# A change to a kernel

A Trainium2 kernel in raw Bass for eight cores. Each change is traced through the code before it is run; then its result is given, and at the end why.

## The inputs

From the reference program:

~~~python
D_MODEL = 1024
BATCH = 8
SEQ = 2048
DEPTH = 2
HEAD_DIM = 64
HEADS_PER_GROUP = 4
DILATION_PATTERNS = ((128, 1), (512, 4), (2048, 16))
N_DIL_GROUPS = len(DILATION_PATTERNS)
N_ATTN_HEADS = N_DIL_GROUPS * HEADS_PER_GROUP
ATTN_WIDTH = N_ATTN_HEADS * HEAD_DIM
ATTN_OUT_WIDTH = HEADS_PER_GROUP * HEAD_DIM
POOL_WINDOWS = (2, 4, 8, 16)
POOL_GROUP_WIDTH = 128
POOL_WIDTH = len(POOL_WINDOWS) * POOL_GROUP_WIDTH
N_BRANCHES = 2
IN_WIDTH = 3 * ATTN_WIDTH + POOL_WIDTH + N_BRANCHES * D_MODEL
N_BUCKETS = 32
MAX_DISTANCE = 1024
N_EXPERT_GROUPS = 8
EXPERTS_PER_GROUP = 8
N_EXPERTS = N_EXPERT_GROUPS * EXPERTS_PER_GROUP
TOP_K_IN_GROUP = 2
D_EXPERT = 512
MOE_BLOCK = 128
EPS = 1e-6
NEG_INF = -1e30
def setup_inputs(seed: int = 0) -> dict:
    key = jax.random.key(seed)
    ks = jax.random.split(key, 16)
    f32 = jnp.float32
    nrm = lambda k, shape, fan_in: jax.random.normal(k, shape, f32) * (fan_in ** -0.5)
    return {
        "x": jax.random.normal(ks[0], (BATCH, SEQ, D_MODEL), f32),
        "rel_bias": jax.random.normal(ks[1], (N_BUCKETS, N_ATTN_HEADS), f32) * 0.3,
        "norm_mix_g": 1.0 + 0.02 * jax.random.normal(ks[2], (DEPTH, D_MODEL), f32),
        "w_in": nrm(ks[3], (DEPTH, D_MODEL, IN_WIDTH), D_MODEL),
        "pool_w": nrm(ks[4], (DEPTH, len(POOL_WINDOWS), POOL_GROUP_WIDTH, POOL_GROUP_WIDTH), POOL_GROUP_WIDTH),
        "pool_scale": 1.0 + 0.1 * jax.random.normal(ks[5], (DEPTH, POOL_WIDTH), f32),
        "w_proj_attn": nrm(ks[6], (DEPTH, ATTN_OUT_WIDTH, D_MODEL), ATTN_OUT_WIDTH),
        "w_proj_pool": nrm(ks[7], (DEPTH, POOL_WIDTH, D_MODEL), POOL_WIDTH),
        "w_out": nrm(ks[8], (DEPTH, D_MODEL, D_MODEL), D_MODEL),
        "norm_ffn_g": 1.0 + 0.02 * jax.random.normal(ks[9], (DEPTH, D_MODEL), f32),
        "w_router_group": nrm(ks[10], (DEPTH, D_MODEL, N_EXPERT_GROUPS), D_MODEL),
        "w_router_expert": nrm(ks[11], (DEPTH, N_EXPERT_GROUPS, D_MODEL, EXPERTS_PER_GROUP), D_MODEL),
        "w_gate_e": nrm(ks[12], (DEPTH, N_EXPERTS, D_MODEL, D_EXPERT), D_MODEL),
        "w_up_e": nrm(ks[13], (DEPTH, N_EXPERTS, D_MODEL, D_EXPERT), D_MODEL),
        "w_down_e": nrm(ks[14], (DEPTH, N_EXPERTS, D_EXPERT, D_MODEL), D_EXPERT),
        "norm_final_g": 1.0 + 0.02 * jax.random.normal(ks[15], (D_MODEL,), f32),
    }
~~~

## The kernel

This version passes the check below. Parts that the changes do not touch are left out, as marked.

~~~python
import math
import numpy as np
import concourse.bass as bass
import concourse.mybir as mybir
from concourse.bass_utils import run_bass_kernel_spmd
F32 = mybir.dt.float32
BF16 = mybir.dt.bfloat16
I32 = mybir.dt.int32
ALU = mybir.AluOpType
AF = mybir.ActivationFunctionType
AX = mybir.AxisListType
S_ = 2048
D = 1024
NT = 16
# ... lines 15 to 26 stand in the diff
def tok_slice(dil, sub, blk):
    st = sub + dil * 128 * blk
# ... lines 29 to 41 left out
        for step in range(1, NATT + 1):
# ... lines 43 to 48 left out
def build():
# ... lines 50 to 56 left out
    w_out_d = dt("w_out", [2, D, D])
    wr_d = dt("wr", [2, D, 72])
    wg_d = dt("w_gate_e", [2, 64, D, 512])
    wu_d = dt("w_up_e", [2, 64, D, 512])
    wd_d = dt("w_down_e", [2, 64, 512, D])
    gvec_d = dt("gvec", [128, 5, D])
# ... lines 63 to 70 stand in the diff
        if name not in sems:
            sems[name] = nc.alloc_semaphore(name)
        return sems[name]
    base = (nc.sbuf_base + 63) // 64 * 64
    def at(name, shape, d, off):
        return nc.alloc_sbuf_tensor_at(name, shape, d, offset=base + off)
    h = at("h", [128, NT, D], F32, 0)
# ... lines 78 to 90 stand in the diff
    A0 = P0 + 49152
    wh = [at("wh%d" % i, [128, 8, 3, 128], BF16, A0 + 6144 * i) for i in range(2)]
    qA0 = [at("qA0_%d" % i, [128, S_], BF16, A0 + 12288 + 4096 * i) for i in range(2)]
    q0B = [at("q0B_%d" % i, [128, S_], BF16, A0 + 20480 + 4096 * i) for i in range(2)]
    kAB = [at("kAB%d" % i, [128, S_], BF16, A0 + 28672 + 4096 * i) for i in range(2)]
# ... lines 96 to 106 left out
    wpa = at("wpa", [128, 4, D], BF16, Q0)
    wpp = at("wpp", [128, 4, D], BF16, Q0 + 8192)
    wo = at("wo", [128, 8, D], BF16, Q0 + 16384)
    wgt = [at("wgt%d" % i, [128, 8, 2, 128], BF16, Q0 + 32768 + 4096 * i) for i in range(2)]
    g0 = at("g0", [128, 512], F32, Q0 + 40960)
    g1 = at("g1", [128, 512], F32, Q0 + 43008)
# ... lines 113 to 146 stand in the diff
    Tb = [Bx[i][:].bitcast(BF16).rearrange("p (c n) -> p c n", c=8) for i in range(2)]
    sc_banks = [B[2], B[3], Bx[0]]
    pv_banks = [B[4], B[5], Bx[1]]
    ident = cf[:, C_ID:C_ID + 128]
    tri = cf[:, C_TRI:C_TRI + 128]
    ones = cf[:, C_ONE:C_ONE + 128]
    sel65 = cf[:, C_SEL:C_SEL + 64]
    iota64 = cf[:, C_IOTA:C_IOTA + 64]
    xtk = lambda tt: xnT[:, tt // 2, (tt % 2) * 1024:(tt % 2) * 1024 + 1024]
    sA = lambda j: smA[:, j, :]
    bc = lambda ap2, n: ap2.unsqueeze(2).to_broadcast([128, NT, n])
    order = list(attn_order())
# ... lines 159 to 166 stand in the diff
    def phase_end(eng, me):
        phase_no[me] += 1
# ... lines 169 to 173 left out
        for tt in range(NT):
# ... lines 175 to 180 left out
    def pe_attn(e, l):
        n_pp = 0
        e.wait_ge(sem("attn_clear"), 7 * (l + 1))
        for kind, a, b in order:
# ... lines 185 to 211 left out
            else:
                hd, u = a, b
                _, sub, blk, kts = units[u]
# ... lines 215 to 253 left out
        for k, what in enumerate(POOL_ORDER):
# ... lines 255 to 268 left out
    def pe_gate(e, l):
        for nm in ("wpa", "wpp", "wo"):
            e.wait_ge(sem(nm), 16 * (l + 1))
        for tb in range(4):
            tsl = slice(tb * 512, (tb + 1) * 512)
            for dc in range(8):
                it = tb * 8 + dc
                G = l * 32 + it
# ... lines 277 to 295 left out
                if dc > 0:
                    e.wait_ge(sem("gate_s1"), G)
# ... lines 298 to 301 left out
            for i in range(8):
                ti, nh = i // 2, i % 2
# ... lines 304 to 317 left out
    def pe_router(e, l):
        e.wait_ge(sem("wr"), 16 * (l + 1))
        for tt in range(NT):
            e.wait_ge(sem("xf"), l * NT + tt + 1)
            for half in range(2):
                if tt >= 2:
                    e.wait_ge(sem("xfT_act" if half == 0 else "xfT_dve"), l * NT + tt - 1)
                bk = 2 + 2 * (tt % 2) + half
                for c4 in range(4):
                    c = half * 4 + c4
                    t = e.transpose(out=B[bk][:, c4 * 128:(c4 + 1) * 128], in_=xf2[tt % 2][:, c * 128:(c + 1) * 128],
                                    identity=ident)
                t.then_inc(sem("xf_tp"), 1)
            if tt > 0:
# ... lines 332 to 337 stand in the diff
                o = B[half][:, t8 * 64:(t8 + 1) * 64]
# ... lines 339 to 395 stand in the diff
        for l in range(2):
            pe_norm(e, l)
# ... lines 398 to 410 left out
    def act_stats(e, n):
        for tt in range(NT):
            if n == 0:
                e.wait_ge(sem("h_in%d" % tt), 16)
            if tt >= 2:
                e.wait_ge(sem("ssq"), n * NT + tt - 1)
            e.activation(out=junk[tt % 2][:], in_=h[:, tt, :], func=AF.Square,
                         accum_out=ssq[:, tt:tt + 1]).then_inc(sem("ssq"), 1)
        e.wait_ge(sem("var"), n + 1)
        e.activation(out=rstd[:], in_=rstd[:], func=AF.Sqrt).then_inc(sem("root"), 1)
    def act_norm(e, l):
        for tt in range(0, NT, 2):
            e.wait_ge(sem("xn_tp"), l * NT + tt + 1)
            e.copy(out=xnT[:, :, tt * 128:(tt + 1) * 128], in_=Tb[0]).then_inc(sem("xnT_act"), 1)
    def act_attn(e, l):
        e.wait_ge(sem("attn_clear"), 7 * (l + 1))
        n_pp = 0
        for kind, a, b in order:
            if kind == "proj":
# ... lines 430 to 432 left out
                if i < 4:
# ... lines 434 to 436 left out
                    e.activation(out=q0B[p % 2][64:128, tsl], in_=pp[64:128, :], func=AF.Copy,
                                 scale=0.125).then_inc(sem("q_out"), 1)
# ... lines 439 to 447 left out
    def act_denom(e, l):
        for i in range(16):
# ... lines 450 to 454 left out
            e.activation(out=rec[0:64, :], in_=rec[0:64, :], func=AF.Exp, scale=-1.0).then_inc(sem("rec"), 1)
    def act_pool(e, l):
        e.wait_ge(sem("u_clear"), 2 * (l + 1))
        e.wait_ge(sem("pscale"), 16)
        for k, what in enumerate(POOL_ORDER):
# ... lines 460 to 462 left out
            for tb in range(4):
# ... lines 464 to 466 left out
                else:
                    t = e.activation(out=mixedT[:, g, tb * 512:(tb + 1) * 512], in_=B[tb][:], func=AF.Copy,
                                     scale=pscale[:, l * 4 + g:l * 4 + g + 1])
                t.then_inc(sem("pool_out"), 1)
    def act_gate(e, l):
        for it in range(32):
            G = l * 32 + it
            e.wait_ge(sem("gate_g0"), G + 1)
            if it > 0:
                e.wait_ge(sem("gate_t1"), G)
            e.activation(out=g0[:], in_=B[2][:], func=AF.Sigmoid).then_inc(sem("gate_s0"), 1)
            e.wait_ge(sem("gate_g1"), G + 1)
            if it > 0:
                e.wait_ge(sem("gate_t2"), G)
            e.activation(out=g1[:], in_=B[3][:], func=AF.Sigmoid).then_inc(sem("gate_s1"), 1)
    def act_router(e, l):
        for tt in range(NT):
# ... lines 484 to 486 left out
            e.copy(out=xfT2[tt % 2][:, 0:4, :],
                   in_=B[2 + 2 * (tt % 2)][:].rearrange("p (a b) -> p a b", a=4)).then_inc(sem("xfT_act"), 1)
        e.wait_ge(sem("t8"), l + 1)
# ... lines 490 to 519 stand in the diff
            act_norm(e, l)
            phase_end(e, "act")
# ... lines 522 to 530 left out
            act_router(e, l)
            phase_end(e, "act")
# ... lines 533 to 538 stand in the diff
        return t.then_inc(sem("dve"), 1)
    def after_step(e):
        e.wait_ge(sem("dve"), steps[0])
    def dve_rstd(e, n):
        e.wait_ge(sem("ssq"), (n + 1) * NT)
        e.tensor_scalar(out=rstd[:], in0=ssq[:], scalar1=1.0 / D, scalar2=1e-6, op0=ALU.mult,
                        op1=ALU.add).then_inc(sem("var"), 1)
        e.wait_ge(sem("root"), n + 1)
        step(e.reciprocal(out=rstd[:], in_=rstd[:]))
        after_step(e)
        e.wait_ge(sem("gv"), 16 * (n + 1))
# ... lines 550 to 552 left out
    def dve_norm(e, l):
        for tt in range(NT):
# ... lines 555 to 557 left out
            if tt % 2 == 1:
                e.wait_ge(sem("xn_tp"), l * NT + tt + 1)
                e.tensor_copy(out=xnT[:, :, tt * 128:(tt + 1) * 128], in_=Tb[1]).then_inc(sem("xnT_dve"), 1)
    def dve_attn(e, l):
        e.wait_ge(sem("attn_clear"), 7 * (l + 1))
        n_pp = 0
        for kind, a, b in order:
# ... lines 565 to 577 left out
            else:
                hd, u = a, b
                _, sub, blk, kts = units[u]
# ... lines 581 to 614 left out
    def dve_gate(e, l):
        for tb in range(4):
            for dc in range(8):
                it = tb * 8 + dc
                G = l * 32 + it
                e.wait_ge(sem("gate_pa"), G + 1)
                e.wait_ge(sem("gate_s0"), G + 1)
                e.tensor_tensor(out=t1[:], in0=g0[:], in1=B[0][:], op=ALU.mult).then_inc(sem("gate_t1"), 1)
                e.wait_ge(sem("gate_pb"), G + 1)
                e.wait_ge(sem("gate_s1"), G + 1)
                e.tensor_tensor(out=t2[:], in0=g1[:], in1=B[1][:], op=ALU.mult).then_inc(sem("gate_t2"), 1)
                e.wait_ge(sem("gate_t2"), G + 1)
                if dc == 0 and tb > 0:
                    e.wait_ge(sem("wo_mm"), l * 32 + tb * 8)
                e.tensor_tensor(out=yT[:, dc, :], in0=t1[:], in1=t2[:], op=ALU.add).then_inc(sem("gate_y"), 1)
                e.wait_ge(sem("gate_y"), G + 1)
            for i in range(8):
                tt, nsl = tb * 4 + i // 2, slice(i % 2 * 512, (i % 2 + 1) * 512)
                e.wait_ge(sem("wo_mm"), l * 32 + tb * 8 + i + 1)
                e.tensor_tensor(out=h[:, tt, nsl], in0=h[:, tt, nsl], in1=B[i % 4][:], op=ALU.add).then_inc(sem("resid"), 1)
    def dve_logits(e, l, tt):
        e.wait_ge(sem("logit"), l * NT + tt + 1)
        e.tensor_copy(out=lgA[:, tt, :], in_=B[tt % 2][:, 0:72]).then_inc(sem("logit_out"), 1)
    def dve_router(e, l):
        T = NT
        for tt in range(NT):
            if tt >= 2:
                e.wait_ge(sem("xf_tp"), 2 * (l * NT + tt - 1))
                e.wait_ge(sem("xtok"), l * NT + tt - 1)
            dve_norm_tile(e, tt, xf2[tt % 2][:]).then_inc(sem("xf"), 1)
# ... lines 645 to 647 left out
            e.tensor_copy(out=xfT2[tt % 2][:, 4:8, :],
                          in_=B[3 + 2 * (tt % 2)][:].rearrange("p (a b) -> p a b", a=4)).then_inc(sem("xfT_dve"), 1)
            if tt > 0:
# ... lines 651 to 656 stand in the diff
        e.tensor_tensor(out=t8A[:], in0=lgA[:, :, 0:8], in1=bc(sA(0), 8), op=ALU.subtract).then_inc(sem("t8"), 1)
        e.wait_ge(sem("t8_exp"), l + 1)
        step(e.tensor_reduce(out=sA(2), in_=t8A[:], axis=AX.X, op=ALU.add))
        after_step(e)
        step(e.reciprocal(out=sA(3), in_=sA(2)))
        step(e.tensor_scalar(out=t8A[:], in0=ohgA[:], scalar1=-1.0, scalar2=1e9, op0=ALU.add, op1=ALU.mult))
        after_step(e)
        step(e.tensor_tensor(out=emA[:].rearrange("p t (g e) -> p t g e", g=8),
                             in0=lgA[:, :, 8:72].rearrange("p t (g e) -> p t g e", g=8),
                             in1=t8A[:].unsqueeze(3).to_broadcast([128, T, 8, 8]), op=ALU.add))
        after_step(e)
        step(e.tensor_reduce(out=sA(4), in_=emA[:], axis=AX.X, op=ALU.max))
        after_step(e)
        step(e.tensor_tensor(out=oh1A[:], in0=emA[:], in1=bc(sA(4), 64), op=ALU.is_equal))
        after_step(e)
        step(e.scalar_tensor_tensor(out=em2A[:], in0=oh1A[:], scalar=-1e9, in1=emA[:], op0=ALU.mult, op1=ALU.add))
        after_step(e)
        step(e.tensor_reduce(out=sA(5), in_=em2A[:], axis=AX.X, op=ALU.max))
        after_step(e)
        step(e.tensor_tensor(out=oh2A[:], in0=em2A[:], in1=bc(sA(5), 64), op=ALU.is_equal))
        e.tensor_tensor(out=sA(6), in0=sA(5), in1=sA(4), op=ALU.subtract).then_inc(sem("gap"), 1)
        e.wait_ge(sem("gap_exp"), l + 1)
        step(e.tensor_scalar(out=sA(8), in0=sA(7), scalar1=1.0, scalar2=None, op0=ALU.add))
        after_step(e)
        step(e.reciprocal(out=sA(9), in_=sA(8)))
        after_step(e)
        step(e.tensor_tensor(out=sA(10), in0=sA(9), in1=sA(3), op=ALU.mult))
# ... lines 684 to 744 stand in the diff
        for l in range(2):
# ... lines 746 to 762 left out
        for tt in range(NT):
# ... lines 764 to 783 left out
    def pool_gate(e, l):
# ... lines 785 to 788 left out
        for it in range(32):
            dc = it % 8
            if it >= 2:
                e.wait_ge(sem("gate_g1"), l * 32 + it - 1)
# ... lines 793 to 849 stand in the diff
            pool_pool(e, l)
# ... lines 851 to 857 left out
    def sp_gv(e, n):
        e.dma_start(out=gv[:], in_=gvec_d[:, n, :]).then_inc(sem("gv"), 16)
    def sp_program(e):
        e.dma_start(out=cf[:], in_=cf_d).then_inc(sem("cf"), 16)
        e.dma_start(out=pscale[:], in_=pscale_d).then_inc(sem("pscale"), 16)
        for tt in range(NT):
            e.dma_start(out=h[:, tt, :], in_=x_d[tt * 128:(tt + 1) * 128, :]).then_inc(sem("h_in%d" % tt), 16)
        for l in range(2):
# ... lines 866 to 896 stand in the diff
            e.wait_ge(sem("ob"), tt + 1)
# ... lines 898 to 916 left out
def _host_consts(rel_bias):
    kk = np.arange(128)[:, None]
# ... lines 919 to 928 left out
    cf = np.zeros((128, C_N), np.float32)
# ... lines 930 to 933 left out
    for g, w in enumerate(POOLW):
        e = np.ones(16, np.float32)
        for i in range(8):
            cnt = min(i + w - w // 2, S_) - max(i - w // 2, 0)
            e[i] = w / cnt
            ii = S_ - 8 + i
            cnt = min(ii + w - w // 2, S_) - max(ii - w // 2, 0)
# ... lines 941 to 946 stand in the diff
           w_router_group, w_router_expert, w_gate_e, w_up_e, w_down_e, norm_final_g, _cores=8):
    f = lambda a: np.ascontiguousarray(np.asarray(a, dtype=np.float32))
    x = f(x)
    rel_bias = f(rel_bias)
    biasT, cf = _host_consts(rel_bias)
    gvec = np.stack([f(norm_mix_g)[0], f(norm_ffn_g)[0], f(norm_mix_g)[1], f(norm_ffn_g)[1], f(norm_final_g)], 0)
    gvec = np.ascontiguousarray(np.broadcast_to(gvec[None], (128, 5, D)))
    pscale = np.ascontiguousarray(f(pool_scale).reshape(2, 4, 128).transpose(2, 0, 1).reshape(128, 8))
    wre = f(w_router_expert).transpose(0, 2, 1, 3).reshape(2, D, 64)
    wr = np.ascontiguousarray(np.concatenate([f(w_router_group), wre], axis=2))
# ... lines 957 to 971 left out
~~~

## The check

Each version is built for the chip and then run in the instruction-level simulator with its race detector on. The run must end, and the outputs must be finite and agree with the reference within bounds. A version can fail by a data race, a semaphore race, a deadlock, NaN or inf, wrong values, a read of memory that it has not written, or a refusal by the build. The simulator fills memory that was never written with NaN and refuses most reads of bytes that still belong to an earlier tile.

## Change 1, to the kernel above

~~~diff
--- before.py
+++ after.py
@@ -15,12 +15,15 @@
 INW = 4864
 CAPG = 384
 CAPE = 128
+NOV = 31
+NCOL = 96
 NEGM = -30000.0
 GROUPS = ((1, 0), (4, 1), (16, 2))
 POOLW = (2, 4, 8, 16)
 C_ID, C_TRI, C_ONE, C_IOTA, C_EDGE, C_SEL = 0, 128, 256, 384, 768, 832
-C_N = 896
-NSLOT, NPRE = 8, 4
+C_ID2, C_P2, C_I2K = 896, 928, 929
+C_N = 993
+NSLOT, NPRE = 9, 4
 NPROJ, NATT = 24, 32
 def bias_index(h, ty):
     return h * 3 + ty if h < 8 else 24 + (h - 8)
@@ -63,8 +66,8 @@
     pscale_d = dt("pscale", [128, 8])
     bias_d = dt("biasT", [128, 28, 128])
     cf_d = dt("cf32", [128, C_N])
-    xg_d = dt("xg_scr", [64 * CAPE, D], BF16, kind="Internal")
-    yg_d = dt("yg_scr", [64 * CAPE, D], BF16, kind="Internal")
+    xt_d = dt("xt_scr", [S_, D], BF16, kind="Internal")
+    y2_d = dt("y2_scr", [2 * S_, D], BF16, kind="Internal")
     out_d = dt("out", [S_, D], kind="ExternalOutput")
     sems = {}
     def sem(name):
@@ -78,13 +81,13 @@
     xnT = at("xnT", [128, 8, S_], BF16, 65536)
     biasT = at("biasT_s", [128, 28, 128], BF16, 98304)
     cf = at("cf", [128, C_N], F32, 105472)
-    gv = at("gv", [128, D], F32, 109056)
-    pscale = at("pscale_s", [128, 8], F32, 113152)
-    identb = at("identb", [128, 128], BF16, 113216)
-    ssq = at("ssq", [128, NT], F32, 113472)
-    rstd = at("rstd", [128, NT], F32, 113536)
-    P0 = 115712
-    junk = [at("junk0", [128, D], BF16, 113600), at("junk1", [128, D], BF16, P0 + 95040)]
+    gv = at("gv", [128, D], F32, 109504)
+    pscale = at("pscale_s", [128, 8], F32, 113600)
+    identb = at("identb", [128, 128], BF16, 113664)
+    ssq = at("ssq", [128, NT], F32, 113920)
+    rstd = at("rstd", [128, NT], F32, 113984)
+    P0 = 116096
+    junk = [at("junk0", [128, D], BF16, 114048), at("junk1", [128, D], BF16, P0 + 94656)]
     xnb = [at("xnb%d" % i, [128, D], BF16, P0 + 2048 * i) for i in range(2)]
     oT = at("oT", [128, 4, S_], BF16, P0)
     accO = at("accO", [128, 4, S_], F32, P0 + 16384)
@@ -113,34 +116,58 @@
     t1 = at("t1", [128, 512], F32, Q0 + 45056)
     t2 = at("t2", [128, 512], F32, Q0 + 47104)
     yT = at("yT", [128, 8, 512], BF16, Q0 + 49152)
-    desti = at("desti", [128, NT, 2], I32, P0)
-    cwt = at("cwt", [128, NT, 2], F32, P0 + 128)
-    wslot = [at("ws%d" % i, [128, 4096], BF16, P0 + 256 + 8192 * i) for i in range(NSLOT)]
-    R0 = P0 + 256 + 8192 * NPRE
-    destf = at("destf", [128, NT, 2], F32, R0)
-    wr = at("wr_s", [128, 8, 72], F32, R0 + 128)
-    xf2 = [at("xf%d" % i, [128, D], F32, R0 + 2432 + 4096 * i) for i in range(2)]
-    xfT2 = [at("xfT%d" % i, [128, 8, 128], F32, R0 + 10624 + 4096 * i) for i in range(2)]
-    lgA = at("lgA", [128, NT, 72], F32, R0 + 18816)
-    ohgA = at("ohgA", [128, NT, 8], F32, R0 + 23424)
-    t8A = at("t8A", [128, NT, 8], F32, R0 + 23936)
-    R1 = R0 + 24448
-    emA = at("emA", [128, NT, 64], F32, R1)
-    em2A = at("em2A", [128, NT, 64], F32, R1 + 4096)
-    oh1A = at("oh1A", [128, NT, 64], F32, R1 + 8192)
-    oh2A = at("oh2A", [128, NT, 64], F32, R1 + 12288)
-    ohEA = at("ohEA", [128, NT, 64], F32, R1 + 16384)
-    t64A = at("t64A", [128, NT, 64], F32, R1 + 20480)
-    csA = at("csA", [128, NT, 64], F32, R1 + 24576)
-    rankA = at("rankA", [128, NT, 64], F32, R1 + 28672)
-    smA = at("smA", [128, 16, NT], F32, R1 + 32768)
-    E0 = P0 + 256 + 8192 * NSLOT
-    xe = [at("xe%d" % i, [128, D], BF16, E0 + 2048 * i) for i in range(2)]
-    xeT = [at("xeT%d" % i, [128, 8, 128], BF16, E0 + 4096 + 2048 * i) for i in range(2)]
-    sil = [at("sil%d" % i, [128, 512], F32, E0 + 8192 + 2048 * i) for i in range(2)]
-    hw = [at("hw%d" % i, [128, 512], BF16, E0 + 12288 + 1024 * i) for i in range(2)]
-    ye = [at("ye%d" % i, [128, D], BF16, E0 + 14336 + 2048 * i) for i in range(2)]
-    gy = [at("gy%d" % i, [128, D], BF16, E0 + 18432 + 2048 * i) for i in range(3)]
+    xix = at("xix", [128, NCOL], I32, P0)
+    yix = at("yix", [128, NCOL], I32, P0 + 384)
+    cws = at("cws", [128, NCOL], F32, P0 + 768)
+    wix = at("wix", [128, 32], I32, P0 + 1152)
+    wslot = [at("ws%d" % i, [128, 4096], BF16, P0 + 1536 + 8192 * i if i < 8 else 65536) for i in range(NSLOT)]
+    wov = [at("wov%d" % i, [128, 4096], BF16, 73728 + 8192 * i) for i in range(3)]
+    XE0 = P0 + 1536 + 8192 * NPRE
+    R0 = XE0 + 8192
+    wr = at("wr_s", [128, 8, 72], F32, R0)
+    XF0 = R0 + 2304
+    xf2 = [at("xf%d" % i, [128, D], F32, XF0 + 4096 * i) for i in range(2)]
+    xfT2 = [at("xfT%d" % i, [128, 8, 128], F32, XF0 + 8192 + 4096 * i) for i in range(2)]
+    emA = at("emA", [128, NT, 64], F32, XF0)
+    em2A = at("em2A", [128, NT, 64], F32, XF0 + 4096)
+    t64A = at("t64A", [128, NT, 64], F32, XF0 + 8192)
+    csA = at("csA", [128, NT, 64], F32, XF0 + 12288)
+    ohr = [at("ohr%d" % k, [128, NT, 128], F32, XF0 + 8192 * k) for k in range(2)]
+    lgA = at("lgA", [128, NT, 72], F32, XF0 + 16384)
+    ohgA = at("ohgA", [128, NT, 8], F32, XF0 + 20992)
+    t8A = at("t8A", [128, NT, 8], F32, XF0 + 21504)
+    R1 = XF0 + 22016
+    oh1A = at("oh1A", [128, NT, 64], F32, R1)
+    oh2A = at("oh2A", [128, NT, 64], F32, R1 + 4096)
+    ohEA = at("ohEA", [128, NT, 64], F32, R1 + 8192)
+    val = [at("val%d" % k, [128, NT, 2, NCOL], F32, R1 + 12288 * k) for k in range(2)]
+    ovc = at("ovc", [128, 32, 64], F32, R1 + 12288)
+    R2 = R1 + 24576
+    smA = at("smA", [128, 12, NT], F32, R2)
+    code = at("code", [128, 2, NT], F32, R2 + 768)
+    codei = at("codei", [128, 2 * NT], I32, R2 + 896)
+    ri = at("ri", [128, 2 * NT], I32, R2 + 1024)
+    qi = at("qi", [128, 2 * NT], I32, R2 + 1152)
+    ei = at("ei", [128, 2 * NT], I32, R2 + 1280)
+    oi = at("oi", [128, 2 * NT], I32, R2 + 1408)
+    rf = at("rf", [128, 2 * NT], F32, R2 + 1536)
+    colf = at("colf", [128, 2 * NT], F32, R2 + 1664)
+    tmp32 = [at("tmp32_%d" % i, [128, 32], F32, R2 + 1792 + 128 * i) for i in range(3)]
+    cnti = at("cnti", [128, 64], I32, R2 + 2176)
+    nov = at("nov", [128, 64], F32, R2 + 2432)
+    ovend = at("ovend", [128, 64], F32, R2 + 2688)
+    tab = at("tab", [128, 64], F32, R2 + 2944)
+    zero64 = at("zero64", [128, 64], F32, R2 + 3200)
+    t96 = at("t96", [128, NCOL], F32, R2 + 3456)
+    y96 = at("y96", [128, NCOL], F32, R2 + 3840)
+    assert R2 + 4224 <= 212800
+    xe = [at("xe%d" % i, [128, D], BF16, XE0 + 2048 * i) for i in range(4)]
+    E0 = P0 + 1536 + 8192 * 8
+    xeT = [at("xeT%d" % i, [128, 8, 128], BF16, E0 + 2048 * i) for i in range(2)]
+    sil = [at("sil%d" % i, [128, 512], F32, E0 + 4096 + 2048 * i) for i in range(2)]
+    hw = [at("hw%d" % i, [128, 512], BF16, E0 + 8192 + 1024 * i) for i in range(2)]
+    ye = [at("ye%d" % i, [128, D], BF16, E0 + 10240 + 2048 * i) for i in range(3)]
+    yt = [at("yt%d" % i, [128, 2, D], BF16, 73728 + 4096 * i) for i in range(4)]
     ob = [at("ob%d" % i, [128, D], F32, P0 + 4096 * i) for i in range(2)]
     B = [nc.alloc_psum_tensor("ps_B%d" % i, [128, 512], F32) for i in range(6)]
     Bx = [nc.alloc_psum_tensor("ps_Bx%d" % i, [128, 512], F32) for i in range(2)]
@@ -159,8 +186,20 @@
     units = [(hd,) + u for hd in range(12) for u in attn_units(hd)]
     def wview(m):
         return wslot[m % NSLOT][:].rearrange("p (c n) -> p c n", c=4 if m % 3 == 2 else 8)
+    blocks = []
+    for ex_ in range(64):
+        blocks.append(("main", ex_, ex_))
+        if ex_ % 2 == 1 and ex_ // 2 < NOV:
+            blocks.append(("over", ex_ // 2, 64 + ex_ // 2))
+    NBLK = len(blocks)
+    place = {b[2]: i for i, b in enumerate(blocks)}
+    def block_weight(i, j):
+        kind, n, _ = blocks[i]
+        if kind == "main":
+            return wview(3 * n + j)
+        return wov[j][:].rearrange("p (c n) -> p c n", c=4 if j == 2 else 8)
     def w_loaded(l, m):
-        per = [len(range(s, 192, NSLOT)) for s in range(NSLOT)]
+        per = [len(range(s_, 192, NSLOT)) for s_ in range(NSLOT)]
         return 16 * (l * per[m % NSLOT] + m // NSLOT + 1)
     ENGINES = ("pe", "act", "dve", "pool", "sp")
     phase_no = {e: 0 for e in ENGINES}
@@ -332,6 +371,8 @@
                 pe_logits(e, l, tt - 1)
         pe_logits(e, l, NT - 1)
         e.wait_ge(sem("onehots"), l + 1)
+        e.matmul(out=B[2][:, 0:64], lhsT=ones, rhs=csA[:, NT - 1, :], start=True, stop=False)
+        e.matmul(out=B[2][:, 0:64], lhsT=ones, rhs=ohEA[:, NT - 1, :], start=False, stop=True).then_inc(sem("count_mm"), 1)
         for half in range(2):
             for t8 in range(8):
                 tt = half * 8 + t8
@@ -339,57 +380,69 @@
                 e.matmul(out=o, lhsT=tri, rhs=ohEA[:, tt, :], start=True, stop=False)
                 t = e.matmul(out=o, lhsT=ones, rhs=csA[:, tt, :], start=False, stop=True)
             t.then_inc(sem("rank_mm"), 1)
+        for i in range(32):
+            e.wait_ge(sem("val"), l * 32 + i + 1)
+            t = e.matmul(out=B[3][:, 0:2 * NCOL], lhsT=ohr[i // NT][:, i % NT, :],
+                         rhs=val[i // NT][:, i % NT, :, :].rearrange("p a b -> p (a b)"), start=(i == 0), stop=(i == 31))
+        t.then_inc(sem("slots_mm"), 1)
     def bank(i):
         return B[i % 6]
-    def pe_expert_b(e, l, ex):
-        X = l * 64 + ex
-        n = dn_bank(ex)
+    def up_bank(i):
+        return 0 if i == 0 else 4 * i - 2
+    def dn_bank(i):
+        return 4 * i + 4 if i < NBLK - 1 else 4 * i + 2
+    bank_use = {}
+    for i_ in range(NBLK):
+        bank_use[up_bank(i_)] = ("sil", i_)
+        bank_use[up_bank(i_) + 1] = ("hw", i_)
+        bank_use[dn_bank(i_)] = ("ye0", i_)
+        bank_use[dn_bank(i_) + 1] = ("ye1", i_)
+    def wait_bank(e, l, n):
+        if n >= 6:
+            what, i = bank_use[n - 6]
+            e.wait_ge(sem(what), l * NBLK + i + 1)
+    def wait_weight(e, l, i, j):
+        kind, n, _ = blocks[i]
+        if kind == "main":
+            e.wait_ge(sem("ws%d" % ((3 * n + j) % NSLOT)), w_loaded(l, 3 * n + j))
+        else:
+            e.wait_ge(sem("wov%d" % j), 16 * (l * NOV + n + 1))
+    def pe_down(e, l, i):
+        X = l * NBLK + i
+        n = dn_bank(i)
+        w = block_weight(i, 2)
         e.wait_ge(sem("hw"), X + 1)
-        e.wait_ge(sem("ws%d" % ((3 * ex + 2) % NSLOT)), w_loaded(l, 3 * ex + 2))
+        wait_weight(e, l, i, 2)
         for nh in range(2):
             wait_bank(e, l, n + nh)
             for fc in range(4):
-                t = e.matmul(out=bank(n + nh)[:], lhsT=hw[ex % 2][:, fc * 128:(fc + 1) * 128],
-                             rhs=wview(3 * ex + 2)[:, fc, nh * 512:(nh + 1) * 512], start=(fc == 0), stop=(fc == 3))
+                t = e.matmul(out=bank(n + nh)[:], lhsT=hw[i % 2][:, fc * 128:(fc + 1) * 128],
+                             rhs=w[:, fc, nh * 512:(nh + 1) * 512], start=(fc == 0), stop=(fc == 3))
             t.then_inc(sem("down%d" % nh), 1)
-    def up_bank(ex):
-        return 0 if ex == 0 else 4 * ex - 2
-    def dn_bank(ex):
-        return 4 * ex + 4 if ex < 63 else 4 * 63 + 2
-    bank_use = {}
-    for ex_ in range(64):
-        bank_use[up_bank(ex_)] = ("sil", ex_)
-        bank_use[up_bank(ex_) + 1] = ("hw", ex_)
-        bank_use[dn_bank(ex_)] = ("ye0", ex_)
-        bank_use[dn_bank(ex_) + 1] = ("ye1", ex_)
-    def wait_bank(e, l, n):
-        if n >= 6:
-            what, ex = bank_use[n - 6]
-            e.wait_ge(sem(what), l * 64 + ex + 1)
     def pe_experts(e, l):
-        for ex in range(64):
-            k = ex % 2
-            X = l * 64 + ex
-            e.wait_ge(sem("xe%d" % k), 16 * (l * 32 + ex // 2 + 1))
-            if ex >= 2:
+        for i in range(NBLK):
+            k = i % 2
+            X = l * NBLK + i
+            e.wait_ge(sem("xe%d" % (i % 4)), 16 * (l * len(range(i % 4, NBLK, 4)) + i // 4 + 1))
+            if i >= 2:
                 e.wait_ge(sem("xeT"), X - 1)
             for c in range(8):
-                t = e.transpose(out=Tb[k][:, c, :], in_=xe[k][:, c * 128:(c + 1) * 128], identity=identb[:])
+                t = e.transpose(out=Tb[k][:, c, :], in_=xe[i % 4][:].rearrange("p (q c) -> p c q", c=8)[:, c, :], identity=identb[:])
             t.then_inc(sem("xe_tp"), 1)
             e.wait_ge(sem("xeT"), X + 1)
             for j in range(2):
-                m = 3 * ex + j
-                n = up_bank(ex) + j
+                n = up_bank(i) + j
+                w = block_weight(i, j).rearrange("p c (q f) -> p c f q", f=4)
                 wait_bank(e, l, n)
-                e.wait_ge(sem("ws%d" % (m % NSLOT)), w_loaded(l, m))
+                wait_weight(e, l, i, j)
                 for fc in range(4):
                     for c in range(8):
-                        t = e.matmul(out=bank(n)[:, fc * 128:(fc + 1) * 128], lhsT=wview(m)[:, c, fc * 128:(fc + 1) * 128],
+                        t = e.matmul(out=bank(n)[:, fc * 128:(fc + 1) * 128], lhsT=w[:, c, fc, :],
                                      rhs=xeT[k][:, c, :], start=(c == 0), stop=(c == 7))
                 t.then_inc(sem("gate_mm" if j == 0 else "up_mm"), 1)
-            if ex > 0:
-                pe_expert_b(e, l, ex - 1)
-        pe_expert_b(e, l, 63)
+            if i > 0:
+                pe_down(e, l, i - 1)
+        pe_down(e, l, NBLK - 1)
     def pe_program(e):
         e.wait_ge(sem("identb"), 1)
         e.wait_ge(sem("biasT"), 16)
@@ -490,30 +543,26 @@
         e.activation(out=t8A[:], in_=t8A[:], func=AF.Exp).then_inc(sem("t8_exp"), 1)
         e.wait_ge(sem("gap"), l + 1)
         e.activation(out=sA(7), in_=sA(6), func=AF.Exp).then_inc(sem("gap_exp"), 1)
-        for half in range(2):
-            e.wait_ge(sem("rank_mm"), l * 2 + half + 1)
-            e.copy(out=rankA[:, half * 8:(half + 1) * 8, :],
-                   in_=B[half][:].rearrange("p (a c) -> p a c", c=64)).then_inc(sem("rank"), 1)
     def act_experts(e, l):
-        for ex in range(65):
-            if ex < 64:
-                X = l * 64 + ex
-                k = ex % 2
+        for i in range(NBLK + 1):
+            if i < NBLK:
+                X = l * NBLK + i
+                k = i % 2
                 e.wait_ge(sem("xe_tp"), X + 1)
-                if ex >= 2:
+                if i >= 2:
                     e.wait_ge(sem("up_mm"), X - 1)
                 e.copy(out=xeT[k][:], in_=Tb[k]).then_inc(sem("xeT"), 1)
                 e.wait_ge(sem("gate_mm"), X + 1)
-                if ex >= 2:
+                if i >= 2:
                     e.wait_ge(sem("hw"), X - 1)
-                e.activation(out=sil[k][:], in_=bank(up_bank(ex))[:], func=AF.Silu).then_inc(sem("sil"), 1)
-            if ex > 0:
-                X = l * 64 + ex - 1
-                k = (ex - 1) % 2
+                e.activation(out=sil[k][:], in_=bank(up_bank(i))[:], func=AF.Silu).then_inc(sem("sil"), 1)
+            if i > 0:
+                X = l * NBLK + i - 1
+                c = blocks[i - 1][2]
                 e.wait_ge(sem("down0"), X + 1)
-                if ex >= 3:
-                    e.wait_ge(sem("yg%d" % k), 16 * (l * 32 + (ex - 1) // 2))
-                e.copy(out=ye[k][:, 0:512], in_=bank(dn_bank(ex - 1))[:]).then_inc(sem("ye0"), 1)
+                wait_ye(e, l, i - 1)
+                e.activation(out=ye[(i - 1) % 3][:, 0:512], in_=bank(dn_bank(i - 1))[:], func=AF.Copy,
+                             scale=cws[:, c:c + 1]).then_inc(sem("ye0"), 1)
     def act_program(e):
         for l in range(2):
             act_stats(e, 2 * l)
@@ -533,6 +582,9 @@
             act_experts(e, l)
             phase_end(e, "act")
         act_stats(e, 4)
+    def wait_ye(e, l, i):
+        if i >= 3:
+            e.wait_ge(sem("ys%d" % (i % 3)), 16 * (l * len(range(i % 3, NBLK, 3)) + i // 3))
     steps = [0]
     def step(t):
         steps[0] += 1
@@ -651,6 +703,7 @@
                 dve_logits(e, l, tt - 1)
         dve_logits(e, l, NT - 1)
         e.wait_ge(sem("logit_out"), (l + 1) * NT)
+        e.wait_ge(sem("xtok"), (l + 1) * NT)
         step(e.tensor_reduce(out=sA(0), in_=lgA[:, :, 0:8], axis=AX.X, op=ALU.max))
         after_step(e)
         step(e.tensor_tensor(out=ohgA[:], in0=lgA[:, :, 0:8], in1=bc(sA(0), 8), op=ALU.is_equal))
@@ -684,61 +737,104 @@
         after_step(e)
         step(e.tensor_tensor(out=sA(11), in0=sA(10), in1=sA(7), op=ALU.mult))
         step(e.tensor_tensor(out=ohEA[:], in0=oh1A[:], in1=oh2A[:], op=ALU.add))
-        e.wait_ge(sem("cs_clear"), l + 1)
+        step(e.memset(csA[:, 0, :], 0.0))
         for tt in range(1, NT):
             after_step(e)
             step(e.tensor_tensor(out=csA[:, tt, :], in0=csA[:, tt - 1, :], in1=ohEA[:, tt - 1, :], op=ALU.add))
         after_step(e)
-        e.tensor_copy(out=t64A[:, 0, 0:1], in_=csA[:, 15, 0:1]).then_inc(sem("onehots"), 1)
+        e.memset(zero64[:], 0.0).then_inc(sem("onehots"), 1)
         e.wait_ge(sem("onehots"), l + 1)
-        e.wait_ge(sem("rank"), 2 * (l + 1))
+        e.wait_ge(sem("count_mm"), l + 1)
+        step(e.tensor_scalar(out=cnti[:], in0=B[2][:, 0:64], scalar1=127.0, scalar2=None, op0=ALU.add))
+        after_step(e)
+        step(e.tensor_scalar(out=cnti[:], in0=cnti[:], scalar1=7, scalar2=None, op0=ALU.logical_shift_right))
+        after_step(e)
+        step(e.tensor_scalar(out=nov[:], in0=cnti[:], scalar1=-1.0, scalar2=0.0, op0=ALU.add, op1=ALU.max))
+        after_step(e)
+        step(e.tensor_tensor_scan(out=ovend[:], data0=nov[:], data1=zero64[:], initial=0.0, op0=ALU.add, op1=ALU.add))
+        after_step(e)
+        step(e.tensor_tensor(out=tab[:], in0=ovend[:], in1=nov[:], op=ALU.subtract))
+        after_step(e)
+        step(e.scalar_tensor_tensor(out=tab[:], in0=tab[:], scalar=131072.0, in1=cf[:, C_I2K:C_I2K + 64], op0=ALU.mult, op1=ALU.add))
+        after_step(e)
+        for half in range(2):
+            e.wait_ge(sem("rank_mm"), l * 2 + half + 1)
+            step(e.tensor_tensor(out=emA[:, half * 8:(half + 1) * 8, :], in0=B[half][:].rearrange("p (a c) -> p a c", c=64),
+                                 in1=tab[:].unsqueeze(1).to_broadcast([128, 8, 64]), op=ALU.add))
+        after_step(e)
         for k, ohk in ((0, oh1A), (1, oh2A)):
-            step(e.tensor_tensor(out=t64A[:], in0=ohk[:], in1=rankA[:], op=ALU.mult))
+            step(e.tensor_tensor(out=t64A[:], in0=ohk[:], in1=emA[:], op=ALU.mult))
             after_step(e)
-            step(e.tensor_reduce(out=sA(12 + k), in_=t64A[:], axis=AX.X, op=ALU.add))
+            step(e.tensor_reduce(out=code[:, k, :], in_=t64A[:], axis=AX.X, op=ALU.add))
             after_step(e)
-            step(e.tensor_tensor(out=t64A[:], in0=ohk[:], in1=iota64.unsqueeze(1).to_broadcast([128, T, 64]), op=ALU.mult))
-            after_step(e)
-            step(e.tensor_reduce(out=sA(14 + k), in_=t64A[:], axis=AX.X, op=ALU.add))
-            after_step(e)
-            step(e.scalar_tensor_tensor(out=destf[:, :, k], in0=sA(14 + k), scalar=float(CAPE), in1=sA(12 + k),
-                                        op0=ALU.mult, op1=ALU.add))
-            step(e.tensor_scalar(out=sA(1), in0=sA(12 + k), scalar1=float(CAPE), scalar2=1e6, op0=ALU.is_ge, op1=ALU.mult))
-            after_step(e)
-            step(e.tensor_tensor(out=destf[:, :, k], in0=destf[:, :, k], in1=sA(1), op=ALU.add))
-            after_step(e)
-            step(e.tensor_scalar(out=sA(1), in0=sA(12 + k), scalar1=float(CAPE), scalar2=None, op0=ALU.is_lt))
-            after_step(e)
-            step(e.tensor_tensor(out=cwt[:, :, k], in0=sA(10 + k), in1=sA(1), op=ALU.mult))
-            after_step(e)
-        e.tensor_copy(out=desti[:], in_=destf[:]).then_inc(sem("desti"), 1)
-    def dve_expert_b(e, l, ex):
-        X = l * 64 + ex
-        k = ex % 2
+        step(e.tensor_copy(out=codei[:], in_=code[:].rearrange("p a b -> p (a b)")))
+        after_step(e)
+        step(e.tensor_scalar(out=ri[:], in0=codei[:], scalar1=127, scalar2=None, op0=ALU.bitwise_and))
+        step(e.tensor_scalar(out=qi[:], in0=codei[:], scalar1=7, scalar2=15, op0=ALU.logical_shift_right, op1=ALU.bitwise_and))
+        step(e.tensor_scalar(out=ei[:], in0=codei[:], scalar1=11, scalar2=63, op0=ALU.logical_shift_right, op1=ALU.bitwise_and))
+        step(e.tensor_scalar(out=oi[:], in0=codei[:], scalar1=17, scalar2=None, op0=ALU.logical_shift_right))
+        after_step(e)
+        step(e.tensor_copy(out=rf[:], in_=ri[:]))
+        step(e.tensor_tensor(out=tmp32[0][:], in0=oi[:], in1=qi[:], op=ALU.add))
+        after_step(e)
+        step(e.scalar_tensor_tensor(out=tmp32[1][:], in0=tmp32[0][:], scalar=63.0, in1=ei[:], op0=ALU.add, op1=ALU.subtract))
+        after_step(e)
+        step(e.scalar_tensor_tensor(out=tmp32[2][:], in0=qi[:], scalar=0.0, in1=tmp32[1][:], op0=ALU.is_gt, op1=ALU.mult))
+        after_step(e)
+        step(e.tensor_tensor(out=colf[:], in0=tmp32[2][:], in1=ei[:], op=ALU.add))
+        after_step(e)
+        for i in range(32):
+            k, tt = i // NT, i % NT
+            iot = cf[:, C_IOTA:C_IOTA + 128]
+            e.tensor_scalar(out=ohr[k][:, tt, :], in0=iot, scalar1=rf[:, i:i + 1], scalar2=None, op0=ALU.is_equal)
+            e.tensor_scalar(out=val[k][:, tt, 0, :], in0=iot[:, 0:NCOL], scalar1=colf[:, i:i + 1],
+                            scalar2=cf[:, C_ID2 + i:C_ID2 + i + 1], op0=ALU.is_equal, op1=ALU.mult)
+            e.tensor_scalar(out=val[k][:, tt, 1, :], in0=iot[:, 0:NCOL], scalar1=colf[:, i:i + 1],
+                            scalar2=sA(10 + k)[:, tt:tt + 1], op0=ALU.is_equal, op1=ALU.mult).then_inc(sem("val"), 1)
+        e.wait_ge(sem("slots_mm"), l + 1)
+        step(e.tensor_scalar(out=t96[:], in0=B[3][:, 0:NCOL], scalar1=0.0, scalar2=1.0e6, op0=ALU.is_equal, op1=ALU.mult))
+        step(e.tensor_copy(out=cws[:], in_=B[3][:, NCOL:2 * NCOL]))
+        after_step(e)
+        step(e.scalar_tensor_tensor(out=yix[:], in0=B[3][:, 0:NCOL], scalar=-1.0, in1=t96[:], op0=ALU.add, op1=ALU.add))
+        after_step(e)
+        e.tensor_scalar(out=xix[:], in0=yix[:], scalar1=1, scalar2=None, op0=ALU.logical_shift_right).then_inc(sem("slots"), 1)
+        e.wait_ge(sem("slots"), l + 1)
+        step(e.tensor_tensor(out=ovc[:], in0=ovend[:].unsqueeze(1).to_broadcast([128, 32, 64]),
+                             in1=cf[:, C_IOTA:C_IOTA + 32].unsqueeze(2).to_broadcast([128, 32, 64]), op=ALU.is_le))
+        after_step(e)
+        step(e.tensor_reduce(out=tmp32[0][:], in_=ovc[:], axis=AX.X, op=ALU.add))
+        after_step(e)
+        step(e.tensor_scalar(out=tmp32[1][:], in0=tmp32[0][:], scalar1=63.5, scalar2=1.0e6, op0=ALU.is_gt, op1=ALU.mult))
+        after_step(e)
+        step(e.scalar_tensor_tensor(out=tmp32[2][:], in0=tmp32[0][:], scalar=128.0, in1=tmp32[1][:], op0=ALU.mult, op1=ALU.add))
+        after_step(e)
+        e.tensor_scalar(out=wix[:], in0=tmp32[2][:], scalar1=cf[:, C_P2:C_P2 + 1], scalar2=float(l * 8192),
+                        op0=ALU.add, op1=ALU.add).then_inc(sem("wix"), 1)
+    def dve_down(e, l, i):
+        X = l * NBLK + i
+        c = blocks[i][2]
         e.wait_ge(sem("down1"), X + 1)
-        if ex >= 2:
-            e.wait_ge(sem("yg%d" % k), 16 * (l * 32 + ex // 2))
-        e.tensor_copy(out=ye[k][:, 512:1024], in_=bank(dn_bank(ex) + 1)[:]).then_inc(sem("ye1"), 1)
+        wait_ye(e, l, i)
+        e.tensor_scalar(out=ye[i % 3][:, 512:1024], in0=bank(dn_bank(i) + 1)[:], scalar1=cws[:, c:c + 1], scalar2=None,
+                        op0=ALU.mult).then_inc(sem("ye1"), 1)
     def dve_experts(e, l):
-        for ex in range(64):
-            X = l * 64 + ex
-            k = ex % 2
+        for i in range(NBLK):
+            X = l * NBLK + i
+            k = i % 2
             e.wait_ge(sem("sil"), X + 1)
             e.wait_ge(sem("up_mm"), X + 1)
-            if ex >= 2:
+            if i >= 2:
                 e.wait_ge(sem("down1"), X - 1)
-            e.tensor_tensor(out=hw[k][:], in0=sil[k][:], in1=bank(up_bank(ex) + 1)[:], op=ALU.mult).then_inc(sem("hw"), 1)
-            if ex > 0:
-                dve_expert_b(e, l, ex - 1)
-        dve_expert_b(e, l, 63)
-        for i in range(32):
-            tt, k = i // 2, i % 2
-            G = l * 32 + i
-            e.wait_ge(sem("gy%d" % (i % 3)), 16 * (l * len(range(i % 3, 32, 3)) + i // 3 + 1))
-            if k == 1:
-                e.wait_ge(sem("comb"), G)
-            e.scalar_tensor_tensor(out=h[:, tt, :], in0=gy[i % 3][:], scalar=cwt[:, tt, k:k + 1], in1=h[:, tt, :],
-                                   op0=ALU.mult, op1=ALU.add).then_inc(sem("comb"), 1)
+            e.tensor_tensor(out=hw[k][:], in0=sil[k][:], in1=bank(up_bank(i) + 1)[:], op=ALU.mult).then_inc(sem("hw"), 1)
+            if i > 0:
+                dve_down(e, l, i - 1)
+        dve_down(e, l, NBLK - 1)
+        for tt in range(NT):
+            G = l * 2 * NT + 2 * tt
+            e.wait_ge(sem("yt%d" % (tt % 4)), 16 * (l * 4 + tt // 4 + 1))
+            e.tensor_tensor(out=h[:, tt, :], in0=h[:, tt, :], in1=yt[tt % 4][:, 0, :], op=ALU.add).then_inc(sem("comb"), 1)
+            e.wait_ge(sem("comb"), G + 1)
+            e.tensor_tensor(out=h[:, tt, :], in0=h[:, tt, :], in1=yt[tt % 4][:, 1, :], op=ALU.add).then_inc(sem("comb"), 1)
     def dve_program(e):
         e.wait_ge(sem("cf"), 16)
         e.tensor_copy(out=identb[:], in_=ident).then_inc(sem("identb"), 1)
@@ -793,57 +889,78 @@
             for t_ in range(2):
                 e.dma_start(out=wgt[it % 2][:, :, t_, :], in_=wgates[:, :, t_, dc * 128:(dc + 1) * 128]).then_inc(sem("wgt%d" % (it % 2)), 16)
     def pool_weight(e, l, m):
-        src = (wg_d, wu_d, wd_d)[m % 3][l, m // 3].rearrange("(c p) n -> p c n", p=128)
+        src = (wg_d, wu_d, wd_d)[m % 3][l, m // 3].rearrange("(p c) n -> p c n", p=128)
         e.dma_start(out=wview(m), in_=src).then_inc(sem("ws%d" % (m % NSLOT)), 16)
     def pool_router(e, l):
         for m in range(NPRE):
             pool_weight(e, l, m)
-        e.memset(csA[:, 0, :], 0.0).then_inc(sem("cs_clear"), 1)
+        for i in range(4):
+            e.memset(xe[i][:], 0.0).then_inc(sem("xe_clear"), 1)
         for tt in range(NT):
             e.wait_ge(sem("xf"), l * NT + tt + 1)
             e.tensor_copy(out=xtk(tt), in_=xf2[tt % 2][:]).then_inc(sem("xtok"), 1)
-        e.wait_ge(sem("desti"), l + 1)
-    bc_reg = nc.gpsimd.alloc_register("bc_reg")
+        e.wait_ge(sem("xe_clear"), 4 * (l + 1))
+        e.wait_ge(sem("slots"), l + 1)
+    xt_bound = nc.gpsimd.alloc_register("xt_bound")
+    y2_bound = nc.gpsimd.alloc_register("y2_bound")
+    w_bound = nc.gpsimd.alloc_register("w_bound")
+    def pool_rows(e, l, i):
+        c = blocks[i][2]
+        if i >= 4:
+            e.wait_ge(sem("xe_tp"), l * NBLK + i - 3)
+        e.indirect_dma_start(out=xe[i % 4][:], out_offset=None, in_=xt_d,
+                             in_offset=bass.IndirectOffsetOnAxis(ap=xix[:, c:c + 1], axis=0),
+                             bounds_check=xt_bound, oob_is_err=False).then_inc(sem("xe%d" % (i % 4)), 16)
+    def pool_over_weights(e, l, j):
+        if j > 0:
+            e.wait_ge(sem("down1"), l * NBLK + place[64 + j - 1] + 1)
+        for n, w_d in enumerate((wg_d, wu_d, wd_d)):
+            rows = w_d.rearrange("l e (p c) n -> (l e p) (c n)", p=128)
+            e.indirect_dma_start(out=wov[n][:], out_offset=None, in_=rows,
+                                 in_offset=bass.IndirectOffsetOnAxis(ap=wix[:, j:j + 1], axis=0),
+                                 bounds_check=w_bound, oob_is_err=False).then_inc(sem("wov%d" % n), 16)
+    def pool_store(e, l, i):
+        c = blocks[i][2]
+        e.wait_ge(sem("ye0"), l * NBLK + i + 1)
+        e.wait_ge(sem("ye1"), l * NBLK + i + 1)
+        e.indirect_dma_start(out=y2_d, out_offset=bass.IndirectOffsetOnAxis(ap=yix[:, c:c + 1], axis=0),
+                             in_=ye[i % 3][:], in_offset=None, bounds_check=y2_bound,
+                             oob_is_err=False).then_inc(sem("ys%d" % (i % 3)), 16)
     def pool_experts(e, l):
-        e.wait_ge(sem("xtok"), (l + 1) * NT)
-        e.wait_ge(sem("xg_init"), 16 * 64)
-        for i in range(32):
-            tt, k = i // 2, i % 2
-            if i >= 8:
-                e.wait_ge(sem("xgs%d" % (i % 8)), 16 * (l * 4 + i // 8))
-            e.indirect_dma_start(out=xg_d, out_offset=bass.IndirectOffsetOnAxis(ap=desti[:, tt, k:k + 1], axis=0),
-                                 in_=xtk(tt), in_offset=None, bounds_check=bc_reg,
-                                 oob_is_err=False).then_inc(sem("xgs%d" % (i % 8)), 16)
+        for i in range(3):
+            pool_rows(e, l, i)
         for m in range(NPRE, NSLOT):
             pool_weight(e, l, m)
         for i in range(3):
-            e.memset(gy[i][:], 0.0).then_inc(sem("gy_clear"), 1)
-        for ex in range(65):
-            if ex < 64:
+            e.memset(wov[i][:], 0.0).then_inc(sem("wov_clear"), 1)
+        e.wait_ge(sem("wix"), l + 1)
+        e.wait_ge(sem("wov_clear"), 3 * (l + 1))
+        pool_over_weights(e, l, 0)
+        for i in range(NBLK + 2):
+            if i + 3 < NBLK:
+                pool_rows(e, l, i + 3)
+            if i < NBLK and blocks[i][0] == "main":
                 for j in range(2):
-                    if 3 * ex + j + NSLOT < 192:
-                        e.wait_ge(sem("gate_mm" if j == 0 else "up_mm"), l * 64 + ex + 1)
-                        pool_weight(e, l, 3 * ex + j + NSLOT)
-            if ex > 0 and 3 * ex - 1 + NSLOT < 192:
-                e.wait_ge(sem("down1"), l * 64 + ex)
-                pool_weight(e, l, 3 * ex - 1 + NSLOT)
-        e.wait_ge(sem("gy_clear"), 3 * (l + 1))
-        e.wait_ge(sem("yg0"), 16 * 32 * (l + 1))
-        e.wait_ge(sem("yg1"), 16 * 32 * (l + 1))
-        for i in range(32):
-            tt, k = i // 2, i % 2
-            if i >= 3:
-                e.wait_ge(sem("comb"), l * 32 + i - 2)
-            e.indirect_dma_start(out=gy[i % 3][:, :], out_offset=None, in_=yg_d,
-                                 in_offset=bass.IndirectOffsetOnAxis(ap=desti[:, tt, k:k + 1], axis=0),
-                                 bounds_check=bc_reg, oob_is_err=False).then_inc(sem("gy%d" % (i % 3)), 16)
+                    m = 3 * blocks[i][1] + j + NSLOT
+                    if m < 192:
+                        e.wait_ge(sem("gate_mm" if j == 0 else "up_mm"), l * NBLK + i + 1)
+                        pool_weight(e, l, m)
+            if 0 < i <= NBLK:
+                kind, n, _ = blocks[i - 1]
+                if kind == "main" and 3 * n + 2 + NSLOT < 192:
+                    e.wait_ge(sem("down1"), l * NBLK + i)
+                    pool_weight(e, l, 3 * n + 2 + NSLOT)
+                if kind == "over" and n + 1 < NOV:
+                    pool_over_weights(e, l, n + 1)
+            if i >= 2:
+                pool_store(e, l, i - 2)
     def pool_program(e):
-        e.reg_mov(bc_reg, 64 * CAPE - 1)
+        e.reg_mov(xt_bound, S_ - 1)
+        e.reg_mov(y2_bound, 2 * S_ - 1)
+        e.reg_mov(w_bound, 2 * 64 * 128 - 1)
         e.dma_start(out=biasT[:], in_=bias_d).then_inc(sem("biasT"), 16)
         for l in range(2):
             phase_end(e, "pool")
-            if l == 0:
-                e.memset(junk[0][:], 0.0).then_inc(sem("junk_clear"), 1)
             pool_attn(e, l)
             phase_end(e, "pool")
             phase_end(e, "pool")
@@ -866,31 +983,24 @@
             sp_gv(e, 2 * l)
             e.wait_ge(sem("gv"), 16 * (2 * l + 1))
             phase_end(e, "sp")
-            if l == 0:
-                e.wait_ge(sem("junk_clear"), 1)
-                for a_ in range(64):
-                    e.dma_start(out=xg_d[a_ * 128:(a_ + 1) * 128, :], in_=junk[0][:]).then_inc(sem("xg_init"), 16)
-                e.wait_ge(sem("xg_init"), 16 * 64)
             phase_end(e, "sp")
             phase_end(e, "sp")
             phase_end(e, "sp")
             phase_end(e, "sp")
             sp_gv(e, 2 * l + 1)
             e.dma_start(out=wr[:], in_=wr_d[l].rearrange("(c p) n -> p c n", p=128)).then_inc(sem("wr"), 16)
+            for tt in range(NT):
+                e.wait_ge(sem("xtok"), l * NT + tt + 1)
+                e.dma_start(out=xt_d[tt * 128:(tt + 1) * 128, :], in_=xtk(tt)).then_inc(sem("xt%d" % (tt % 3)), 16)
+            for i in range(3):
+                e.wait_ge(sem("xt%d" % i), 16 * (l + 1) * len(range(i, NT, 3)))
             phase_end(e, "sp")
-            for i in range(8):
-                e.wait_ge(sem("xgs%d" % i), 16 * 4 * (l + 1))
-            for ex in range(65):
-                if ex < 64:
-                    k = ex % 2
-                    if ex >= 2:
-                        e.wait_ge(sem("xe_tp"), l * 64 + ex - 1)
-                    e.dma_start(out=xe[k][:], in_=xg_d[ex * CAPE:(ex + 1) * CAPE, :]).then_inc(sem("xe%d" % k), 16)
-                if ex > 0:
-                    k = (ex - 1) % 2
-                    e.wait_ge(sem("ye0"), l * 64 + ex)
-                    e.wait_ge(sem("ye1"), l * 64 + ex)
-                    e.dma_start(out=yg_d[(ex - 1) * CAPE:ex * CAPE, :], in_=ye[k][:]).then_inc(sem("yg%d" % k), 16)
+            for i in range(3):
+                e.wait_ge(sem("ys%d" % i), 16 * (l + 1) * len(range(i, NBLK, 3)))
+            for tt in range(NT):
+                if tt >= 4:
+                    e.wait_ge(sem("comb"), l * 2 * NT + 2 * (tt - 3))
+                e.dma_start(out=yt[tt % 4][:], in_=y2_d[tt * 256:(tt + 1) * 256, :].rearrange("(p k) n -> p k n", k=2)).then_inc(sem("yt%d" % (tt % 4)), 16)
             phase_end(e, "sp")
         sp_gv(e, 4)
         for tt in range(NT):
@@ -941,6 +1051,10 @@
             e[8 + i] = w / cnt
         cf[:, C_EDGE + g * 16:C_EDGE + g * 16 + 16] = e[None, :]
     cf[64, C_SEL:C_SEL + 64] = 1.0
+    i = np.arange(32)[None, :]
+    cf[:, C_ID2:C_ID2 + 32] = 2 * (i % NT * 128 + kk) + i // NT + 1
+    cf[:, C_P2] = np.arange(128)
+    cf[:, C_I2K:C_I2K + 64] = 2048 * np.arange(64)[None, :]
     return biasT, cf
 _NC_CACHE = {}
 def kernel(x, rel_bias, norm_mix_g, w_in, pool_w, pool_scale, w_proj_attn, w_proj_pool, w_out, norm_ffn_g,
~~~

### Trace

1. Hunks in order.
- Constants: NSLOT 8→9, NOV 31, NCOL 96, C_N 993.
- DRAM: xg/yg replaced by xt_d [2048,1024] and y2_d [4096,1024].
- SBUF: cf grows, so gv through P0 shift; junk1 moves.
- MoE buffers are re-laid: xix, yix, cws, wix, wslot (slot 8 at 65536), wov, xe (4), yt, router scratch.
- Blocks: 64 main plus 31 over, so NBLK = 95.
- PE: count into B[2], ranks into B[0]/B[1], slots into B[3]; expert loops run over blocks.
- ACT: rank copy removed; ye scaled by cws.
- DVE: slot tables built; ye scaled; yt summed into h.
- Pool: gathers (xe), scatters (ys), over weights (wov).
- SP: stores xt, loads yt; xg_init and junk_clear gone.
- Host: cf columns ID2, P2 and I2K.

2. Fixed area. cf takes 993·4 = 3972 bytes, 105472 to 109444, below gv at 109504. gv ends at 113600, pscale at 113632, identb 113664–113920, ssq to 113984, rstd to 114048, junk0 to 116096 = P0. No overlap. C_IOTA = 384 to C_EDGE = 768 still gives the 128-wide iota slices.

3. Router scratch. XE0 = P0+34304, R0 = P0+42496, XF0 = P0+44800, R1 = P0+66816, R2 = P0+91392. R2+4224 = P0+95616 = 211712, under the asserted 212800; junk1 ends at 210752+2048 = 212800. junk1 overlaps zero64 and t96. DVE writes those only after `e.wait_ge(sem("ssq"), (n + 1) * NT)` in dve_rstd, so the squares have landed.

4. Does emA over xf2[0] collide with Pool's copy of xf2? `e.wait_ge(sem("xtok"), (l + 1) * NT)` was added before the first reduce, and the logit waits cover PE's reads of xf2 and xfT2. ohr[1] covers t64A and csA; PE's last csA read is under rank_mm, which DVE awaits for both halves before it builds ohr. val[0] covers oh1A, oh2A and ohEA, read by the same rank matmuls and by DVE steps already awaited. ovc covers val[1] and is written after slots_mm. These all close.

5. PSUM in the router. The count goes to B[2] after `onehots`; DVE reads B[2] after count_mm while PE writes B[0] and B[1]. DVE reads B[0] after rank_mm 1 while PE may write B[1], a different bank. Slots build up in B[3], 192 columns, one start, read after slots_mm. B[3]'s earlier reader was DVE itself. No bank collision.

6. Expert-phase weight slots, by address. `wslot[i]` sits at P0+1536+8192·i for i<8:
- slots 0–3: P0+1536 to P0+34304
- slot 4: P0+34304 to P0+42496
- slots 5–7: up to P0+67072
- slot 8: 65536 to 73728

xe is `at("xe%d" % i, [128, D], BF16, XE0 + 2048 * i) for i in range(4)`, with `XE0 = P0 + 1536 + 8192 * NPRE`. NPRE = 4 gives XE0 = P0+34304, and four tiles of 2048 bytes end at P0+42496. Question: do xe[0..3] and wslot[4] share bytes? They share all 8192 bytes per partition.

7. Are the two live at the same time? In the router phase only slots 0–3 are loaded (`range(NPRE)`), so the xe memsets meet no weights there. In pool_experts the first lines are `for i in range(3): pool_rows(e, l, i)`, which gather rows into xe[0], xe[1] and xe[2] with incs on xe0, xe1, xe2. Next comes `for m in range(NPRE, NSLOT): pool_weight(e, l, m)`, and m = 4 has `wview(4)` = wslot[4], a write over all of xe[0..3] with inc on ws4. pool_weight holds no wait, and pool_rows waits only when i >= 4. So two DMAs write the same bytes with no completion wait between them.

8. Could the Pool queue order them? The Trainium skill's page on DMA bandwidth and descriptors says two DMAs through the same engine or queue are not ordered and that the completion semaphore is the only order available. Nothing here waits on xe0 before issuing m = 4, so issue order does not close it.

9. The readers. PE at block 0 waits `xe0` ≥ 16 and transposes xe[0], with no relation to ws4; the m = 4 weight write is unordered against that read too. Block 1 is expert 1, whose up weight is m = 4, read at `block_weight(1, 1)` after ws4. Meanwhile `pool_rows(e, l, i + 3)` at i = 0 gathers into xe[3], again inside wslot[4], before PE reads that weight. At i = 1, pool_rows for block 4 waits only xe_tp ≥ 1 and writes xe[0] over m = 4's bytes. The overlap therefore recurs on every trip, in both layers.

10. Is there a printed line that moves one of the two away? E0 = P0+1536+65536 places xeT, sil, hw and ye after slot 7; xe is the only expert buffer still based on XE0, and wslot's formula skips nothing at index 4. The conflict stands.

11. Remaining places. wslot[8] and wov cover xnT, which holds the xtok rows; SP reads these into xt_d and waits xt0..2 before its phase_end, and the phase-end body is left out but separates the phases. yt covers wov[0] and wov[1]; SP loads yt only after all ys counts, which imply the last over block's down1. DRAM y2_d is read after the same waits.

12. Deadlock. ye reuse: ACT's copy for block i−1 needs the store of i−4, issued at Pool trip i−2. Pool trip i waits gate_mm of block i, whose row gather was issued at trip i−3. Slots 4–8 preload m up to 8, enough for experts 0–2; trip 0 then issues m = 9 and 10. Over block 0 (i = 2) gets its weights before the loop. No cycle appears. Bank use: up at 4i−2 and down at 4i+4, the last down at 378 = 4·94+2; each reuse is six banks later under wait_bank. It closes.

13. Forecast. Everything through the router looks ordered. At the opening of the expert phase of layer 0, the gathers into xe[0..2] and the unawaited weight load into wslot[4] hit identical bytes, on every schedule unordered. Corrupted tokens and weights would give wrong values as a consequence, but the race detector should report the overlapping accesses first. A data race is the expected failure.

Verdict before the run: it fails with a data race (chance of passing: 4 in 100).

### Result

The version failed with a data race.

~~~text
RaceCondition: Single-core race (core 0)
WRITE(ws4_98) without proper synchronization with prior op WRITE(xe0_145) that updates xe0 to 16, but this WRITE only waited on xe0 >= 0. Both are SDMA packets (numbered per (queue, engine) ring, over the whole run, in the order their producers registered them): prior is packets on SWDGE queue 0 (qPoolDynamic) engines 0,1,2,3,4,5,6,7,8,9,10,11,12,13,14,15 (#92 on engine 0); current is packets on SWDGE queue 0 (qPoolDynamic) engines 0,1,2,3,4,5,6,7,8,9,10,11,12,13,14,15 (#95 on engine 0): same ring (engine 0), but no packet from #92 up to (not including) #95 carries DMB or WB, and a bit on the  [cut]
Prior Instruction I-36040 :  PL DMACopy out=[dt.bfloat16@xe0_145_set:[[1024, 128], [1, 1024]]] in=[dt.bfloat16@xt_scr_set:[[1024, 2048], [1, 1024]], dt.int32@xix_90_set:[[96, 128], [1, 1]], R[Pool_xt_bound]] queue=qPoolDynamic mode=Copy oob_is_err=False cce_op=AluOpType.bypass single_packet=False ant_dge_precooked=False  update:S[xe0]+=16
Current Instruction I-36043 :  PL DMACopy out=[dt.bfloat16@ws4_98_set:[[4096, 128], [1, 4096]]] in=[dt.float32@w_up_e_set+524288:[[4096, 128], [1, 4096]]] queue=qPoolDynamic mode=Copy oob_is_err=True cce_op=AluOpType.bypass single_packet=False ant_dge_precooked=False  update:S[ws4]+=16
~~~

## Trying a fix

Steps 6 and 7 found it: WRITE(xe0_145) is the gather by `pool_rows`, WRITE(ws4_98) the m = 4 load, on shared bytes. The message is cut. Slots 4 to 7 must skip the 8192 bytes of `xe`, and `E0` must move equally.

~~~diff
--- before.py
+++ after.py
@@ -121,5 +121,5 @@
     cws = at("cws", [128, NCOL], F32, P0 + 768)
     wix = at("wix", [128, 32], I32, P0 + 1152)
-    wslot = [at("ws%d" % i, [128, 4096], BF16, P0 + 1536 + 8192 * i if i < 8 else 65536) for i in range(NSLOT)]
+    wslot = [at("ws%d" % i, [128, 4096], BF16, P0 + 1536 + 8192 * (i + (i >= NPRE)) if i < 8 else 65536) for i in range(NSLOT)]
     wov = [at("wov%d" % i, [128, 4096], BF16, 73728 + 8192 * i) for i in range(3)]
     XE0 = P0 + 1536 + 8192 * NPRE
@@ -163,5 +163,5 @@
     assert R2 + 4224 <= 212800
     xe = [at("xe%d" % i, [128, D], BF16, XE0 + 2048 * i) for i in range(4)]
-    E0 = P0 + 1536 + 8192 * 8
+    E0 = P0 + 1536 + 8192 * 9
     xeT = [at("xeT%d" % i, [128, 8, 128], BF16, E0 + 2048 * i) for i in range(2)]
     sil = [at("sil%d" % i, [128, 512], F32, E0 + 4096 + 2048 * i) for i in range(2)]
~~~

Slots 4 to 7 now take P0+42496 to P0+75264, and `E0` starts there. The last `ye` ends at P0+91648, below `junk1` at P0+94656. `xeT` touches `ovc` and `ye[2]` touches `smA` by 256 bytes each, across the router's phase end, which is likely a full barrier. Slots stay below `ovc`. No count or wait changes, so the main risk is a second fault that the race hid. Chance of passing: 90 in 100.

The patched version passed the check.

The run confirms the cure: it passed, with `xe` and `wslot` on separate bytes. The run was of the check, not of a chip. No wait was added and no part of the change is given up. The two hunks were not tested apart. The forecast names only `xeT` over `ovc`; `sil`, `hw` and part of `ye` also lie on it. Its "likely a full barrier" is a guess at the left-out `phase_end` body.

## Why change 1 failed

The rule that decides the case is on the Trainium skill's DMA page: of two DMAs on one queue, the later one's writes are not ordered after the earlier one's writes, and the order that a kernel author has is a wait on the completion semaphore. Here both DMAs write the same bytes, and Pool does not wait for the first before it issues the second.

In the kernel before the change the same preload loop was safe, because `E0` put `xe` after every slot.

A chip would be harmed too. Even in perfect issue order, the m = 4 load overwrites gathered rows and later gathers overwrite that weight (not run).

The trace in hindsight. The forecast was right. Steps 6 to 8 decided it.

Slips that do not touch the verdict:
- Step 1, "junk1 moves": its offset from `P0` changes, but its address stays 210752, since 115712 + 95040 and 116096 + 94656 are equal.
- Step 4, "oh1A, oh2A and ohEA, read by the same rank matmuls": those matmuls read `ohEA`, `csA`, `tri` and `ones`, never `oh1A` or `oh2A`.
- Step 4, "ovc covers val[1]": `ovc` is 8192 bytes, `val[1]` 12288.
- Step 9, "before PE reads that weight": nothing orders the gather into `xe[3]` against that read, so it may land before or after it.
- Step 9, "on every trip": `if i + 3 < NBLK` stops the gathers after trip 91.
- Step 12, "up at 4i−2": block 0 uses bank 0.

Step 11 rested on the left-out `phase_end` body. The patched version keeps the code of steps 11 and 12, except for the moved slots and the buffers that move with `E0`, and no fault there was reported.

To carry over. When a change re-lays SBUF by hand, work out the end address of each rotating buffer, and for every overlap find what orders the two uses; issue order on one DMA queue does not order a later write or read after an earlier write.
